# A change to a kernel

A Trainium2 kernel in raw Bass. Each change is traced through the code before it is run; then its result is given, and at the end why.

## The inputs

From the reference program:

~~~python
D_MODEL = 1024
BATCH = 1
SEQ = 256
DEPTH = 2
GRID_W = 64
HEAD_DIM = 128
ATTN_WIDTH = D_MODEL
N_HEADS = ATTN_WIDTH // HEAD_DIM
N_KV_HEADS = 2
GROUP = N_HEADS // N_KV_HEADS
KV_WIDTH = N_KV_HEADS * HEAD_DIM
Q_BLOCK = 128
ROPE_THETA = 10000.0
ROPE_HALF = HEAD_DIM // 2
POOL_WINDOWS = (2, 4, 8, 16)
N_POOL_GROUPS = 4
POOL_WIDTH = D_MODEL // 2
POOL_GROUP_DIM = POOL_WIDTH // N_POOL_GROUPS
IN_COLS = ATTN_WIDTH + 2 * KV_WIDTH + POOL_WIDTH + 2 * D_MODEL
N_PEER_HEADS = 8
PEER_QUERY_DIM = 512
SUBKEY_DIM = PEER_QUERY_DIM // 2
N_KEYS = 128
N_EXPERTS = N_KEYS * N_KEYS
PEER_TOPK = 16
TOKEN_BLOCK = 128
N_ADA = 6
EPS = 1e-6
DEPTH_2 = 4
N_MIXERS = 3
HEAD_DIM_2 = 64
ROT_DIM = HEAD_DIM_2 // 4
ROPE_THETA_2 = 500000.0
NORM_EPS = 1e-6
D_FF = 4 * D_MODEL
DIFF_HEADS = D_MODEL // (2 * HEAD_DIM_2)
DIFF_QK_WIDTH = DIFF_HEADS * 2 * HEAD_DIM_2
DIFF_V_DIM = 2 * HEAD_DIM_2
DIFF_IN = 2 * DIFF_QK_WIDTH + DIFF_HEADS * DIFF_V_DIM
DENSE_Q_BLOCK = 128
MOBA_TOPK = 3
def setup_inputs(seed=0):
    out = dict(first_inputs(seed))
    for name, value in second_inputs(seed + 1).items():
        if name != "x":
            out[name + "_2"] = value
    return out
def setup_inputs(seed=0):
    import zlib
    import numpy as np
    out = dict(_drawn_inputs(seed))
    spreads = {}
    factors = {'q_norm_w': 8.0,
     'k_norm_w': 8.0,
     'pool_scale': 2.972,
     'mlp_norm_g_2': 3.204,
     'diff_lam_q2_2': 4.059,
     'diff_subln_g_2': 3.852,
     'swa_b_in_2': 25.668,
     'swa_sinks_2': 18.377,
     'final_norm_g_2': 7.86}
    for name, (base, spread) in spreads.items():
        noise = np.random.default_rng([zlib.crc32(name.encode()), seed]).standard_normal(out[name].shape)
        drawn = base * np.exp(spread * noise) if base else spread * noise
        out[name] = __import__('jax').numpy.asarray(drawn.astype(out[name].dtype))
    for name, factor in factors.items():
        out[name] = (out[name] * factor).astype(out[name].dtype)
    return out
~~~

## The kernel

This version passes the check below. Parts that the changes do not touch are left out, as marked.

~~~python
from contextlib import ExitStack
import concourse.bass as bass
import numpy as np
from concourse import mybir
F32 = mybir.dt.float32
F32R = mybir.dt.float32r
I32 = mybir.dt.int32
U32 = mybir.dt.uint32
ALU = mybir.AluOpType
ACT = mybir.ActivationFunctionType
AX = mybir.AxisListType.X
P = 128
D = 1024
S = 256
NT = S // P
KC = D // P
UC = 512
RING = 4
# ... lines 19 to 21 left out
EPS = 1e-6
# ... lines 23 to 27 left out
NKEY = 128
# ... lines 29 to 31 left out
NSET = 4
# ... lines 33 to 105 left out
DIFF = Mixer(16, 2, 128, 2048, 2, 1, 16, 0.125, "causal")
# ... lines 107 to 113 left out
    def __init__(self, ring=RING):
        self.ring = ring
        self.unit = 0
        self.lin = 0
        self.tr = 0
        self.norm = 0
        self.xn = 0
# ... lines 121 to 125 left out
        self.slot = [0] * ring
# ... lines 127 to 138 left out
SWA_HIGH_AT = {13: 0, 15: 1, 16: 2, 17: 3}
SPREAD_AT = {3: 1, 6: 2, 9: 3}
O_HIGH_AT = {5: 0, 7: 1, 9: 2, 12: 3}
# ... lines 142 to 146 left out
    at, n = {}, [0] * RING
    for u, slot in FIRST_UNITS + LATER_UNITS:
        n[slot] += 1
        at[u] = (slot, 16 * n[slot])
    return at
UNIT_AT = unit_table()
# ... lines 153 to 160 left out
def program(nc, T, out):
    with ExitStack() as ctx:
        def sb(name, shape, dt=F32):
            return ctx.enter_context(nc.sbuf_tensor(name, shape, dt))
        def sem(name):
            return ctx.enter_context(nc.semaphore(name))
# ... lines 167 to 171 left out
        ident = cst("ident")
        x = sb("x_res", [P, NT, D])
        xn = sb("xn", [P, NT, D])
        xT_at = nc.sbuf_base
        xT = sb("xT", [P, KC, S])
        tokb_at = nc.sbuf_base
        tokb = sb("tokb", [P, NT, D])
        proj_at = nc.sbuf_base
        proj = sb("proj", [P, NT, 4096])
        ring_at = nc.sbuf_base
        ring = sb("ring", [P, RING, KC, UC])
        vbuf_at = nc.sbuf_base
        vbuf = sb("vbuf", [P, GB, D])
        rowb = sb("rowb", [P, 2, D])
        prow = sb("prow", [P, P])
        pcol = sb("pcol", [P, P])
        modc = sb("modc", [P, 48])
        cact = sb("cact", [P, KC])
        aff = sb("aff", [P, 4, KC])
        wrow = sb("wrow", [P, 4, P])
        st = sb("st", [P, 64])
        sm = sb("sm", [P, 2, NT, S])
        pr = sb("pr", [P, 2, NT, S])
# ... lines 195 to 217 left out
        lin = ctx.enter_context(nc.psum_tensor("lin", [P, 4, 512], F32))
        psT = ctx.enter_context(nc.psum_tensor("psT", [P, 2, 512], F32))
        psS = ctx.enter_context(nc.psum_tensor("psS", [P, 2, 512], F32))
        ubuf = proj[:, :, :].rearrange("p t (b d) -> p (t b) d", d=D)
        poolw = vbuf[:, 0:4, :]
        qkT = vbuf[:, 4:8, :].rearrange("p b (h s) -> p (b h) s", s=S)
        mT = pT[:, :, :, :].rearrange("p a b s -> p (a b) s")
        mixT = xn[:, 0, :].rearrange("p (g s) -> p g s", s=S)
        pool_tmp = sm[:, :, :, :].rearrange("p a b s -> p a (b s)")
        qTx = sm[:, :, :, :].rearrange("p a b s -> p (a b) s")
        skT = pT[:, 0, :, :].rearrange("p a (b k) -> p (a b) k", k=NKEY)
        x_row = psT[:, :, :].rearrange("p b n -> p (b n)")
        topb = rope_t[:, :, :].rearrange("p a (b n) -> p a b n", b=2)
        skn = ring[:, 2, 0:2, :].rearrange("p j (q d) -> p j q d", q=2)
# ... lines 232 to 269 left out
        mix_at = [[proj[:, t, 0:4 * UC].rearrange("p (k n) -> p k n", n=UC) for t in range(2)],
                  [vbuf[:, 4 + 2 * t:6 + 2 * t, :].rearrange("p b (k n) -> p (b k) n", n=UC) for t in range(2)]]
        mix_sums = modc[:, 0:4 * NMIX]
        ada_acc = rope_t[:, :, :].rearrange("p (a b) n -> p a (b n)", a=2)
# ... lines 274 to 299 left out
        def part(p, which, kind, w):
# ... lines 301 to 308 left out
        mix_ld = [sem(f"next_mix_slot_loaded{i}") for i in range(2)]
        s_par = sem("params_loaded")
        s_poolw = sem("pool_weights_loaded")
        ld = [sem(f"ring_slot_loaded{i}") for i in range(RING)]
        x_ready = sem("x_ready")
        n_sq = sem("norm_squares")
        n_rec = sem("norm_reciprocal")
        n_rstd = sem("norm_rstd")
        xn_ready = sem("xn_ready")
        tr_done = sem("transposed")
        tr_used = sem("transposes_copied")
        lin_done = sem("linear_done")
        lin_used = sem("linear_copied")
# ... lines 322 to 324 left out
        s_ada = sem("ada_done")
        acc_ready = sem("ada_partial_sums_ready")
# ... lines 327 to 336 left out
        pv_done = sem("heads_done")
        pv_used = sem("heads_copied")
        pl_mm = sem("pool_matmuls")
# ... lines 340 to 345 stand in the diff
        q_done = sem("peer_query_done")
        q_used = sem("peer_query_copied")
        ps_done = sem("peer_scores_done")
        ps_used = sem("peer_scores_copied")
        idx_ready = sem("expert_indices_ready")
        u_ld = [sem(f"u_rows_landed{i}") for i in range(GB)]
        v_ld = [sem(f"v_set_landed{i}") for i in range(NSET)]
        u_free = sem("u_buffer_free")
        v_free = sem("v_set_free")
# ... lines 355 to 393 left out
        go = sem("layer_go")
        waits_met = sem("waits_met")
        cleared = [ld, sk_ld, mix_ld, [s_par, s_wide, s_poolw, x_ready, n_sq, n_rec, n_rstd,
# ... lines 397 to 403 stand in the diff
                   achain]]
        def wait_loop(eng, s, value, alone=False):
            eng.wait_ge(s, value)
            if alone and not isinstance(value, int):
                eng.sem_inc(waits_met, 1)
        def layer_end(eng, l):
            eng.sem_inc(arrive, 1)
# ... lines 411 to 413 left out
        def _(sp):
            def unit(u, src, *free):
# ... lines 416 to 420 left out
                sp.dma_start((raw_unit(slot) if u[0] == "in" or u in FIRST_ADA else ring[:, slot, :, :].rearrange("p k n -> p (k n)"))
                             .rearrange("p (k n) -> p k n", k=KC), src).then_inc(ld[slot], 16)
# ... lines 423 to 438 left out
            for l in range(DEPTH):
# ... lines 440 to 478 left out
                sp.dma_start(poolw, T["w_pool_o"][l].rearrange("(k p) n -> p k n", p=P)).then_inc(s_poolw, 16)
                unit(("w", 0), cols_of(T["w_out"][l], 0, UC), lin_done, 8)
                unit(("w", 1), cols_of(T["w_out"][l], UC, UC))
                def query_load(h, j, first):
                    if first:
                        sp.wait_ge(*summed(10 + j))
                    else:
                        wait_loop(sp, q_done, 2 * h - 2)
                    sp.dma_start(ring[:, j, :, :], cols_of(T["w_query"][l], h * UC, UC)
# ... lines 488 to 514 stand in the diff
                        keys_load(2 * hp + j, j, False)
                sp.wait_ge(v_free, NSET * 2 * PH)
                sp.dma_start(ring[:, 0, :, :], cols_of(T["w_in"][l + 1] if l + 1 < DEPTH else T["diff_w_in_2"][0], 0, UC)).then_inc(in0_ld, 16)
                if l + 1 == DEPTH:
# ... lines 519 to 524 left out
                sp.sem_inc(go, 1)
            C = Counts(RING2)
            C.slot[0] = -1
            for i, m in enumerate(MIXERS2):
# ... lines 529 to 559 left out
                with sp.Fori(0, 3) as r:
                    for k, src in enumerate((down[2 * r], up[2 * r + 2], down[2 * r + 1], up[2 * r + 3])):
                        wait_loop(sp, lo_ready, 16 * r + NPC * (u0 + k - RING2 + 1))
                        at = (u0 + k) % RING2
# ... lines 564 to 573 left out
        def _(pe):
            def tr_group(C, srcs):
                if C.tr >= 2:
                    pe.wait_ge(tr_used, C.tr - 1)
                for n, src in enumerate(srcs):
                    mm = pe.transpose(psT[:, C.tr % 2, n * P:(n + 1) * P], src, ident)
                mm.then_inc(tr_done, 1)
                C.tr += 1
            def tr_all(C, buf):
                for k in range(0, KC, 2):
                    tr_group(C, [buf[:, t, (k + b) * P:(k + b + 1) * P] for b in range(2) for t in range(NT)])
            def norm(C):
                C.norm += 1
                C.xn += 2
                pe.wait_ge(xn_ready, C.xn)
                tr_all(C, xn)
# ... lines 590 to 599 left out
            def linear_by_k(C, lhs, kc, rhs, at):
                pair = 2 * (C.lin % 2)
                if C.lin >= 2:
                    pe.wait_ge(lin_used, C.lin - 1)
                for k in range(kc):
                    at(k)
                    for t in range(NT):
                        mm = pe.matmul(lin[:, pair + t, :], lhs[:, k, t * P:(t + 1) * P], rhs[:, k, :],
                                       start=(k == 0), stop=(k == kc - 1))
                C.lin += 1
                mm.then_inc(lin_done, 1)
# ... lines 611 to 706 left out
            def mix_sum(n, first=False):
                q = n if first else SUM_AT["mix", n]
                acc = ada_acc[:, q % 2, :]
                pe.wait_ge(pre_acc if first else acc_ready, q + 1)
                done = pre_sum if first else s_ada
                for j in range(4):
                    mm = pe.matmul(psS[:, 0, 256 + 4 * n + j:256 + 4 * n + j + 1], acc[:, j * P:(j + 1) * P],
                                   cst("iota")[:, 1:2], start=True, stop=True, skip_group_check=True)
                mm.then_inc(done, 1)
            def ada_sum(n):
                q = SUM_AT["ada", n]
                pe.wait_ge(acc_ready, q + 1)
                acc = ada_acc[:, q % 2, :]
                row = {4: psS[:, 1, :], 5: psT[:, 1, :], 10: psS[:, 1, :], 11: psS[:, 1, :]}
                if n in row:
                    mm = pe.matmul(row[n], ones, acc, start=True, stop=True)
                else:
                    for j in range(4):
                        mm = pe.matmul(psS[:, 0, 4 * n + j:4 * n + j + 1], acc[:, j * P:(j + 1) * P], ones[:, 0:1],
                                       start=True, stop=True)
                mm.then_inc(s_ada, 1)
# ... lines 728 to 730 left out
            with pe.Fori(0, DEPTH) as l:
# ... lines 732 to 736 left out
                def sums_in(n):
                    def at(p):
                        if p == 2 and 1 <= n < 5:
                            ada_sum(3 + n)
                        if p == 3 and n == 7:
                            ada_sum(8)
# ... lines 743 to 769 left out
                pe.wait_ge(lin_used, C.lin)
# ... lines 771 to 774 left out
                def token_group(g):
                    tr_group(C, [tokb[:, t, (2 * g + b) * P:(2 * g + b + 1) * P] for b in range(2) for t in range(NT)])
# ... lines 777 to 779 left out
                def heads_at(k):
                    if k % 2 == 0:
                        pe.wait_ge(tr_used, tr0 + k // 2 + 1)
                    elif k < 4:
                        token_group(2 + k // 2)
# ... lines 785 to 824 stand in the diff
                        wait_loop(pe, ps_used, h)
                        wait_loop(pe, q_used, 2 * h)
                        wait_loop(pe, sk_used, h)
# ... lines 828 to 834 stand in the diff
                    b = (2, 3, 0, 1)[part]
                    if part == 0:
                        wait_loop(pe, sk_used, h + 1)
                    if part == 2:
                        wait_loop(pe, q_used, 2 * h + 1)
                    for k in range(KC):
                        mm = pe.matmul(psS[:, 1, (b % 2) * S:(b % 2 + 1) * S], ring[:, j, k, b * P:(b + 1) * P],
                                       xT[:, k, :], start=(k == 0), stop=(k == KC - 1))
                    if part % 2:
                        mm.then_inc(q_done, 1)
                def key_scores(h):
                    wait_loop(pe, q_used, 2 * h + 2)
                    for t in range(NT):
                        for q in range(2):
                            for c in range(2):
                                mm = pe.matmul(psS[:, 1, (2 * t + q) * NKEY:(2 * t + q + 1) * NKEY],
                                               qTx[:, 2 * q + c, t * P:(t + 1) * P], skT[:, 2 * q + c, :],
                                               start=(c == 0), stop=(c == 1))
                    mm.then_inc(ps_done, 1)
                def indices_by_pair(c, cb):
                    wait_loop(pe, ri_ready, c + 1)
                    if isinstance(c, int) and c == 1:
                        pe.wait_ge(it_used, 1)
                    pe.matmul(idx_at(cb), rep_i[:, cb % 2, :], cst("g16"), start=True, stop=True,
                              skip_group_check=True).then_inc(it_done, 1)
# ... lines 860 to 866 left out
                def expert_sum(h, j, t, ahead=True, asked=False, last=False):
# ... lines 868 to 870 left out
                    for s in range(NSET):
# ... lines 872 to 879 left out
                        if not last or t == 0:
                            mm.then_inc(v_free, 1)
                        elif s == NSET - 1:
                            mm.then_inc(last_sum, 1)
                        if asked and s < 2:
                            query_rows(h + 2, j, 2 * s)
# ... lines 886 to 903 stand in the diff
                indices_by_pair(1, 1)
                with pe.Fori(0, PH // 2 - 1) as hp:
                    for j in range(2):
                        weights_by_pair(2 * hp + j, j, 0)
                        query_keys(2 * hp + 2 + j, j)
# ... lines 909 to 919 left out
            pe.transpose(psT[:, 0, 0:80], rows2[0:80, :], ident[0:80, 0:80]).then_inc(p_tr, 1)
            pe.wait_ge(p_col, 1)
            def row_groups(C, first, used=None):
                if used is None:
                    pe.wait_ge(x_ready, 1)
# ... lines 925 to 935 left out
            def linear_piece(cols, p):
                pair = 2 * (C.lin % 2)
# ... lines 938 to 951 left out
            for i, m in enumerate(MIXERS2):
                if i == 0:
                    row_groups(C, 0)
                tr0, lin0 = C.tr - 2, C.lin
# ... lines 956 to 1075 left out
        def _(act):
            chain = [0]
            def link(ins):
                chain[0] += 1
                ins.then_inc(achain, 1)
                act.wait_ge(achain, chain[0])
# ... lines 1082 to 1099 left out
            def attention(C, m, beside=None):
                for i in range(m.nsub + 2):
# ... lines 1102 to 1111 left out
                    if i < m.nsub:
# ... lines 1113 to 1120 left out
                        for t in range(NT):
                            if m.join == 1:
                                to = pr[:, g % 2, t, 0:m.keys(t)]
                            else:
                                to = pair_exp(i, t)[:, 0:m.keys(t)]
                            low = (st[:, 12 + 2 * (g % 2) + t:13 + 2 * (g % 2) + t] if m is SWA else smax[:, g % 2, t:t + 1])
                            a = act.activation(to, sm[:, g % 2, t, 0:m.keys(t)], ACT.Exp, bias=low, scale=-1.0,
                                               accum_out=esum[:, i, t:t + 1])
# ... lines 1129 to 1138 left out
            with act.Fori(0, DEPTH) as l:
# ... lines 1140 to 1143 left out
                def first_high(n, p):
                    slot, landed = UNIT_AT["in", n] if n else (0, None)
# ... lines 1146 to 1158 left out
                for n in range(8):
# ... lines 1160 to 1165 left out
                    act.wait_ge(lin_done, C.lin + 1)
                    pair = 2 * (C.lin % 2)
                    a = act.activation(proj[:, :, n * UC:(n + 1) * UC], lin[:, pair:pair + 2, :],
                                       ACT.Copy if n < 4 else ACT.Sigmoid)
                    a.then_inc(lin_used, 1)
                    C.lin += 1
                    if n == 2:
                        act.wait_ge(lin_used, 3)
                        for t in range(NT):
                            for h in range(NQ1 + NKV1):
                                i = 10 * t + h
                                a = act.activation(square_scrap(i), proj[:, t, h * P:(h + 1) * P], ACT.Square,
                                                   accum_out=st[:, 24 + i:25 + i])
                        a.then_inc(hd_sq, 1)
                    if n == 4:
                        act.wait_ge(pl_mm, 1)
                        act.activation(mT.rearrange("p a s -> p (a s)"), x_row, ACT.Copy).then_inc(pl_cp, 1)
                    if n == 5:
                        act.wait_ge(pl_mm, 2)
                        act.wait_ge(p_col, 1)
                        for g in range(NPG):
                            a = act.activation(mixT[:, g, :], psT[:, g // 2, (g % 2) * S:(g % 2 + 1) * S], ACT.Copy, scale=pcol[:, 72 + g:73 + g])
# ... lines 1188 to 1196 stand in the diff
                    for half in range(2):
                        wait_loop(act, q_done, 2 * h + half + 1)
                        lo = 2 - 2 * half
                        act.activation(qTx[:, lo:lo + 2, :].rearrange("p a s -> p (a s)"), psS[:, 1, :], ACT.Copy).then_inc(q_used, 1)
                def token_rows(t):
                    act.activation(x_row, tokb[:, t, :], ACT.Copy).then_inc(xr_ready, 1)
                def gate_exp(h, j, t):
                    cb = NT * j + t
                    wait_loop(act, idx_ready, (h - j) * 2 + cb + 1)
                    act.activation(eg[:, cb, :], tops[:, cb, :], ACT.Exp, bias=nmx[:, cb, :],
                                   accum_out=ers[:, cb, 0:1]).then_inc(gate_ready, 1)
                def hidden_gelu(h, j, t):
# ... lines 1209 to 1217 stand in the diff
                    for j in range(2):
                        hidden_gelu(2 * hp + j, j, 0)
                        token_rows(1)
                        gate_exp(2 * hp + j, j, 1)
                        query_copies(2 * hp + 2 + j)
# ... lines 1223 to 1259 left out
            def high(kind="flat", w=D):
                q0 = NPC * C.unit
                slot, landed = C.next_slot()
                high_at(slot, landed, q0, kind, w, first=(q0 == 0))
            def high_with_xT(C, gains, kind="flat", w=D):
                q0 = NPC * C.unit
                slot, landed = C.next_slot()
# ... lines 1267 to 1364 left out
        def _(dve):
            chain = [0]
            def link(ins):
                chain[0] += 1
                ins.then_inc(dchain, 1)
                dve.wait_ge(dchain, chain[0])
# ... lines 1371 to 1398 left out
            def tr_copy(C, dst, scale=None, shift=None, bank=None):
                dve.wait_ge(tr_done, C.tr + 1)
                for b in range(2):
                    src = (psT[:, C.tr % 2, :] if bank is None else bank)[:, b * S:(b + 1) * S]
                    if scale is None:
                        ins = dve.tensor_copy(dst(b), src)
                    elif shift is None:
                        ins = dve.tensor_scalar(dst(b), src, scale(b), None, ALU.mult)
                    else:
                        ins = dve.tensor_scalar(dst(b), src, scale(b), shift(b), ALU.mult, ALU.add)
                ins.then_inc(tr_used, 1)
                C.tr += 1
            def tr_all(C, scale=None, shift=None):
                for k in range(0, KC, 2):
                    tr_copy(C, lambda b: xT[:, k + b, :],
                            None if scale is None else (lambda b: scale[:, k + b:k + b + 1]),
                            None if shift is None else (lambda b: shift[:, k + b:k + b + 1]))
            def residual_unit(C, gates, n):
                dve.wait_ge(lin_done, C.lin + 1)
                pair = 2 * (C.lin % 2)
                for t in range(NT):
                    xs = x[:, t, n * UC:(n + 1) * UC]
                    tmp = xn[:, t, n * UC:(n + 1) * UC]
                    link(dve.tensor_tensor(tmp, lin[:, pair + t, :], gates[:, n * UC:(n + 1) * UC], ALU.mult))
                    ins = dve.tensor_tensor(xs, xs, tmp, ALU.add)
                ins.then_inc(lin_used, 1)
                C.lin += 1
                if n == 1:
                    dve.wait_ge(lin_used, C.lin)
                    dve.sem_inc(x_ready, 1)
                    C.x += 1
# ... lines 1430 to 1554 left out
            def first_xT(C, g):
# ... lines 1556 to 1562 left out
                dve.wait_ge(tr_used, C.tr)
                dve.sem_inc(xf_ready, 1)
# ... lines 1565 to 1568 left out
            def partial_sums(acc, w, ready, half=None):
                if half != 1:
                    link(dve.tensor_scalar(acc, w[0], cact[:, 0:1], None, ALU.mult))
                for k in {None: range(1, KC), 0: range(1, KC // 2), 1: range(KC // 2, KC)}[half]:
                    ins = dve.scalar_tensor_tensor(out=acc, in0=w[k], scalar=cact[:, k:k + 1], in1=acc,
                                                   op0=ALU.mult, op1=ALU.add)
                    if k < KC - 1:
                        link(ins)
                    else:
                        ins.then_inc(ready, 1)
            def ada_unit(n, half=None):
                q = SUM_AT["ada", n]
                slot, landed = UNIT_AT["ada", n]
                src = raw_unit(slot).rearrange("p (k n) -> p k n", k=KC)
                if half != 1:
                    dve.wait_ge(ld[slot], landed)
# ... lines 1585 to 1595 stand in the diff
                    dve.wait_ge(s_ada, SUM_AT["ada", 9] + 1)
                sums = psS[:, 0, lo:lo + 16] if a else mix_sums[:, :]
                link(dve.tensor_tensor(modc[:, lo:lo + 16], sums, pcol[:, lo:lo + 16], ALU.add))
                link(dve.tensor_scalar(aff[:, a, :], modc[:, lo + 8:lo + 16], 1.0, None, ALU.add))
                link(dve.tensor_tensor(aff[:, a, :], aff[:, a, :], pcol[:, w:w + 8], ALU.mult))
            def gate_row(a, half, src):
                dve.wait_ge(s_ada, SUM_AT["ada", 6 * a + 4 + half] + 1)
# ... lines 1603 to 1615 left out
            dve.sem_inc(x_done, 2)
            with dve.Fori(0, DEPTH) as l:
# ... lines 1618 to 1687 left out
                dve.sem_inc(qk_ready, 1)
# ... lines 1689 to 1696 left out
                    gqa_columns(C, GQA, b)
                dve.wait_ge(lin_used, C.lin)
                attention(C, GQA)
                dve.wait_ge(pv_used, C.out)
# ... lines 1701 to 1738 stand in the diff
                def top16(src, work, n, v, iu):
                    link(dve.max(v[:, 0:8], src))
                    link(dve.max_index(iu[:, 0:8], v[:, 0:8], src))
                    link(dve.match_replace(work, v[:, 0:8], src, -3e38))
                    link(dve.max(v[:, 8:16], work))
                    link(dve.max_index(iu[:, 8:16], v[:, 8:16], work))
                def topk(h, j, t):
                    for part in range(4):
                        topk_part(h, j, t, part)
# ... lines 1748 to 1754 stand in the diff
                    if part < 2:
                        q = part
                        top16(topb[:, 2 * t + q, 0, :], topb[:, 2 * t + q, 1, :], NKEY, vals[:, q, :], idxu[:, q, :])
# ... lines 1758 to 1765 left out
                    if part == 2:
                        link(dve.tensor_copy(idxf[:, :, :], idxu[:, :, :]))
                        link(dve.tensor_tensor(m(0), down(vals[:, 0, :]), along(vals[:, 1, :]), ALU.add))
                        if not (isinstance(h, int) and h < 2):
                            wait_loop(dve, v_free, h * 8 + (4 * t - 8), alone=True)
# ... lines 1771 to 1784 left out
                    dve.sem_inc(idx_ready, 1)
# ... lines 1786 to 1789 left out
                                      ALU.mult).then_inc(ri_ready, 1)
                def along8(a):
                    return a.rearrange("p (a k) -> p a k", a=1).to_broadcast([P, 8, TOPK])
# ... lines 1793 to 1799 stand in the diff
                    c = (h - j) * 2 + cb
                    wait_loop(dve, xr_ready, c + 1)
                    for k in range(TOPK):
                        n = 16 * cb + k
                        wait_loop(dve, u_ld[n % GB], l * LANDED + (h - j) * 64 + 16 * (n // GB + 1))
# ... lines 1805 to 1810 stand in the diff
                    restart_chain()
                    link(dve.reciprocal(ers[:, cb, 1:2], ers[:, cb, 0:1]))
                    wait_loop(dve, gelu_ready, c + 1)
# ... lines 1814 to 1821 left out
                def stationaries(h, j, t):
                    cb = NT * j + t
                    c = (h - j) * 2 + cb
                    if not (isinstance(h, int) and h == 0):
                        wait_loop(dve, v_free, h * 8 + 4 * t)
                    wait_loop(dve, wt_done, c + 1)
                    grid = [P, 4, 4, 32]
                    dve.tensor_tensor(wst[:, cb % 2, :, :].rearrange("p (b s) n -> p b s n", b=4),
                                      cst("m32").rearrange("p (a s n) -> p a s n", a=1, s=4).to_broadcast(grid),
# ... lines 1831 to 1843 stand in the diff
                    stationaries(j, j, t)
                with dve.Fori(1, PH // 2 - 1) as hp:
                    for j in range(2):
                        for t in range(NT):
                            dots(2 * hp + j, j, t)
# ... lines 1849 to 2130 left out
~~~

## The check

Each version is built for the chip and then run in the instruction-level simulator with its race detector on. The run must end, and the outputs must be finite and agree with the reference within bounds. A version can fail by a data race, a semaphore race, a deadlock, NaN or inf, wrong values, a read of memory that it has not written, or a refusal by the build. The simulator fills memory that was never written with NaN and refuses most reads of bytes that still belong to an earlier tile. The race detector takes semaphore waits and drains, with what follows from them, as order. Queue order serves between TensorE's matmuls and transposes, except in the row-tile case below; on another engine it does not order a compute instruction's write after an earlier compute instruction's read, whatever the distance. It also counts as data races, when nothing orders them, two engines on one PSUM bank and 32-partition quadrant, reads included; two matmuls from different row tiles of one tiling mode into one bank and quadrant; and two Pool instructions in which different Q7 cores both read or both write the same 16 partitions, the cores being counted from each operand's start partition. A wait on an engine's compute instruction covers its earlier compute instructions. Most reads of SBUF or PSUM bytes last written under another tensor's name are refused, padding included.

## Change 1, to the kernel above

~~~diff
--- before.py
+++ after.py
@@ -340,6 +340,11 @@
         pl_cp = sem("pool_copied")
         tok_ready = sem("attention_rows_ready")
         merged_ready = sem("merged_ready")
+        x0_ready = sem("first_tile_x_ready")
+        rec0_ready = sem("first_tile_reciprocal")
+        rstd0_ready = sem("first_tile_rstd")
+        ps0_done = sem("first_tile_scores_done")
+        ps0_used = sem("first_tile_scores_copied")
         sk_ld = [sem(f"sub_keys_loaded{i}") for i in range(2)]
         sk_done = sem("sub_keys_transposed")
         sk_used = sem("sub_keys_copied")
@@ -397,7 +402,7 @@
                    xn_ready, tr_done, tr_used, lin_done, lin_used, p_tr, p_col, s_ada,
                    acc_ready, qk_ready, hn_sq, hn_rs, sc_done, sc_used, sm_max,
                    ex_done, pn_done, pt_copied, pt_done, pv_done, pv_used, pl_mm, pl_cp, tok_ready,
-                   merged_ready, sk_done, sk_used, q_done, q_used, ps_done, ps_used,
+                   merged_ready, x0_ready, rec0_ready, rstd0_ready, ps0_done, ps0_used, sk_done, sk_used, q_done, q_used, ps_done, ps_used,
                    idx_ready, u_free, v_free, h_ready, xr_ready, gate_ready, gelu_ready,
                    s_m8, ri_ready, it_done, it_used, rw_ready, wt_done, wst_ready,
                    rl_done, a_done, hi_ready, lo_ready, pc_used, xh_ready, xf_ready, xl_ready, lo3_ready, hd_sq, gate_read,
@@ -488,27 +493,26 @@
                                  if isinstance(h, int) else
                                  T["w_query"][l].rearrange("(k p) (h n) -> h p k n", p=P, n=UC)[h]).then_inc(ld[j], 16)
                 def keys_load(h, j, first):
-                    if first:
-                        sp.wait_ge(lin_done, 13)
-                    else:
+                    if not first:
                         wait_loop(sp, sk_done, h - 1)
-                    sp.dma_start(skn[:, j, :, :], T["sub_keys"][l].rearrange("h q n d -> h n q d")[h]).then_inc(sk_ld[j], 16)
+                    sp.dma_start((pr if first else skn)[:, j, :, :], T["sub_keys"][l].rearrange("h q n d -> h n q d")[h]).then_inc(sk_ld[j], 16)
                 def mix_load(n, *free):
                     sp.wait_ge(*free)
                     for t in range(2):
                         sp.dma_start(mix_at[n % 2][t], cols_of(T["ada_w"][1 - l], n * UC, UC)[:, 4 * t:4 * t + 4, :]).then_inc(mix_ld[n % 2], 16)
                 mix_load(0, pv_done, GQA.nout)
                 mix_load(1, pv_done, GQA.nout)
+                for j in range(2):
+                    keys_load(j, j, True)
                 mix_load(2, acc_ready, SUM_AT["mix", 0] + 1)
                 ada(10, lin_done, 9)
                 mix_load(3, acc_ready, SUM_AT["mix", 1] + 1)
                 ada(11, lin_done, 10)
                 for j in range(2):
                     query_load(j, j, True)
-                for j in range(2):
-                    keys_load(j, j, True)
                 sp.wait_ge(s_ada, len(SUMS))
                 sp.dma_start(m8[:, :], T["consts"][:, CRES:CW]).then_inc(s_m8, 16)
+                sp.wait_ge(lin_done, 18)
                 with sp.Fori(1, PH // 2) as hp:
                     for j in range(2):
                         query_load(2 * hp + j, j, False)
@@ -785,40 +789,78 @@
                 def first_mixes(k):
                     if k == 2:
                         mix_sum(0)
+                    if k == 4:
                         mix_sum(1)
-                def last_sums(k):
-                    if k == 2:
-                        ada_sum(11)
                 for n in range(2):
                     slot, landed = UNIT_AT["o", n]
                     pe.wait_ge(ld[slot], landed)
                     linear_by_k(C, xT, KC, ring[:, slot, :, :], heads_at if n == 0 else first_mixes)
-                tr1 = C.tr
-                def first_merged(k):
-                    if k == 0:
-                        mix_sum(2)
-                        ada_sum(10)
+                def half_linear(bank, t, lhs, kc, rhs, at=None):
+                    for k in range(kc):
+                        if at is not None:
+                            at(k)
+                        mm = pe.matmul(lin[:, bank, :], lhs[:, k, t * P:(t + 1) * P], rhs[:, k, :],
+                                       start=(k == 0), stop=(k == kc - 1))
+                    C.lin += 1
+                    mm.then_inc(lin_done, 1)
+                def row_group(bank, src):
+                    for n in range(4):
+                        mm = pe.transpose(bank[:, n * P:(n + 1) * P], src(n), ident)
+                    mm.then_inc(tr_done, 1)
+                    C.tr += 1
+                def merged_rows(t):
+                    for g in range(2):
+                        pe.wait_ge(merged_ready, 2 * t + g + 1)
+                        row_group(psT[:, g, :], lambda n: tokb[:, t, (4 * g + n) * P:(4 * g + n + 1) * P])
+                def normed_rows(t, bank):
+                    C.xn += 1
+                    pe.wait_ge(xn_ready, C.xn)
+                    for g in range(2):
+                        row_group(bank(g), lambda n: xn[:, 1 - t, (4 * g + n) * P:(4 * g + n + 1) * P])
+                def rows_back(t):
+                    for g in range(2):
+                        row_group(lin[:, g, :], lambda n: xT[:, 4 * g + n, t * P:(t + 1) * P])
+                def out_columns(u):
+                    slot, landed = UNIT_AT["w", u]
+                    pe.wait_ge(ld[slot], landed)
+                    return ring[:, slot, :, :]
+                def copied_from(tr):
+                    def at(k):
+                        if k % 4 == 0:
+                            pe.wait_ge(tr_used, tr + k // 4 + 1)
+                    return at
+                def second_gate(k):
                     if k == 2:
-                        pe.wait_ge(merged_ready, 1)
-                        token_group(0)
-                        token_group(1)
-                def rest_merged(k):
-                    if k % 2 == 0:
-                        pe.wait_ge(tr_used, tr1 + k // 2 + 1)
-                    elif k == 3:
-                        pe.wait_ge(merged_ready, 2)
-                        token_group(2)
-                        token_group(3)
+                        ada_sum(11)
+                def first_query(t):
+                    for b in range(4):
+                        for k in range(KC):
+                            mm = pe.matmul(psS[:, 1, b * P:(b + 1) * P], ring[:, 0, k, b * P:(b + 1) * P],
+                                           xT[:, k, t * P:(t + 1) * P], start=(k == 0), stop=(k == KC - 1))
+                    mm.then_inc(q_done, 1)
+                def first_scores(t):
+                    pe.wait_ge(q_used, t + 1)
+                    for q in range(2):
+                        for c in range(2):
+                            mm = pe.matmul(psS[:, 1, (2 * t + q) * NKEY:(2 * t + q + 1) * NKEY],
+                                           qTx[:, 2 * q + c, t * P:(t + 1) * P], skT[:, 2 * q + c, :],
+                                           start=(c == 0), stop=(c == 1))
+                    mm.then_inc(ps_done if t else ps0_done, 1)
+                lin0, tr1 = C.lin, C.tr
                 pe.wait_ge(s_poolw, 16)
-                linear_by_k(C, mixT, 4, poolw[:, :, 0:UC], lambda k: None)
-                linear_by_k(C, mixT, 4, poolw[:, :, UC:2 * UC], first_merged)
-                for n in range(2):
-                    slot, landed = UNIT_AT["w", n]
-                    pe.wait_ge(ld[slot], landed)
-                    linear_by_k(C, xT, KC, ring[:, slot, :, :], rest_merged if n == 0 else last_sums)
+                pe.wait_ge(lin_used, lin0 - 1)
+                half_linear(0, 0, mixT, 4, poolw[:, :, 0:UC])
+                mix_sum(2)
+                half_linear(1, 0, mixT, 4, poolw[:, :, UC:2 * UC])
+                ada_sum(10)
+                pe.wait_ge(lin_used, lin0)
+                half_linear(2, 1, mixT, 4, poolw[:, :, 0:UC])
+                merged_rows(0)
+                pe.wait_ge(lin_used, lin0 + 2)
+                half_linear(0, 0, xT, KC, out_columns(0), copied_from(tr1))
+                half_linear(1, 0, xT, KC, out_columns(1), second_gate)
+                half_linear(3, 1, mixT, 4, poolw[:, :, UC:2 * UC])
                 mix_sum(3)
-                norm(C)
-                pe.wait_ge(tr_used, C.tr)
                 def query_keys(h, j):
                     wait_loop(pe, sk_ld[j], 16 if isinstance(h, int) and h < 2 else (h - j) * 8 + 16)
                     if not (isinstance(h, int) and h == 0):
@@ -828,7 +870,7 @@
                     for q in range(2):
                         for c in range(2):
                             mm = pe.transpose(psS[:, 1, (2 * q + c) * NKEY:(2 * q + c + 1) * NKEY],
-                                              skn[:, j, q, c * P:(c + 1) * P], ident)
+                                              (pr if isinstance(h, int) and h < 2 else skn)[:, j, q, c * P:(c + 1) * P], ident)
                     mm.then_inc(sk_done, 1)
                     wait_loop(pe, ld[j], (h - j) * 8 + 16 * (QBASE[j] + 1))
                 def query_rows(h, j, part):
@@ -886,18 +928,37 @@
                             query_rows(h + 2, j, 2 * s + 1)
                             if s == 1:
                                 key_scores(h + 2)
-                pe.sem_inc(v_free, NSET)
-                for h in range(2):
-                    query_keys(h, h)
-                    for half in range(2):
-                        query_rows(h, h, 2 * half)
-                        query_rows(h, h, 2 * half + 1)
-                        if h == 0:
-                            for k in range(0, KC, 4):
-                                tr_group(C, [xT[:, k + b, half * P:(half + 1) * P] for b in range(4)])
-                        elif half == 0:
-                            indices_by_pair(0, 0)
-                    key_scores(h)
+                normed_rows(0, lambda g: psT[:, g, :])
+                query_keys(0, 0)
+                pe.wait_ge(sk_used, 1)
+                pe.wait_ge(tr_used, tr1 + 4)
+                first_query(0)
+                tr2 = C.tr
+                merged_rows(1)
+                first_scores(0)
+                pe.wait_ge(lin_used, lin0 + 5)
+                rows_back(0)
+                pe.wait_ge(lin_used, lin0 + 6)
+                half_linear(2, 1, xT, KC, out_columns(0), copied_from(tr2))
+                half_linear(3, 1, xT, KC, out_columns(1))
+                pe.wait_ge(lin_done, lin0 + 8)
+                pe.sem_inc(v_free, NSET - 1)
+                indices_by_pair(0, 0)
+                pe.wait_ge(tr_used, C.tr)
+                normed_rows(1, lambda g: lin[:, g, :])
+                C.norm += 1
+                pe.wait_ge(ps0_used, 1)
+                pe.wait_ge(tr_used, C.tr)
+                first_query(1)
+                rows_back(1)
+                first_scores(1)
+                query_keys(1, 1)
+                pe.wait_ge(sk_done, 2)
+                pe.sem_inc(v_free, 1)
+                for part in range(4):
+                    query_rows(1, 1, part)
+                key_scores(1)
+                pe.wait_ge(tr_used, C.tr)
                 pe.wait_ge(lin_used, C.lin)
                 for b in range(4):
                     mm = pe.matmul(lin[:, b, :], ident, cst("zero"), start=True, stop=False, skip_group_check=True)
@@ -1188,9 +1249,16 @@
                         a.then_inc(pl_cp, 1)
                 attention(C, GQA)
                 act.activation(st[:, 11:12], cst("iota")[:, 0:1], ACT.Sqrt)
-                C.x += 1
-                act.wait_ge(tr_used, 4 + 5 + 4 + 4)
-                norm(C)
+                def norm_row(t, ready, rec, rstd):
+                    act.wait_ge(*ready)
+                    act.activation(tokb[:, t, :], x[:, t, :], ACT.Square, accum_out=st[:, t:t + 1]).then_inc(n_sq, 1)
+                    act.wait_ge(*rec)
+                    act.activation(st[:, 4 + t:5 + t], st[:, 2 + t:3 + t], ACT.Sqrt).then_inc(rstd, 1)
+                act.wait_ge(tr_used, 4 + 5 + 4 + 2)
+                norm_row(0, (x0_ready, 1), (rec0_ready, 1), rstd0_ready)
+                def first_query_copy(t):
+                    act.wait_ge(q_done, t + 1)
+                    act.activation(qTx[:, :, t * P:(t + 1) * P], psS[:, 1, :].rearrange("p (b n) -> p b n", b=4), ACT.Copy).then_inc(q_used, 1)
                 def query_copies(h):
                     wait_loop(act, sk_done, h + 1)
                     act.activation(skT.rearrange("p a k -> p (a k)"), psS[:, 1, :], ACT.Copy).then_inc(sk_used, 1)
@@ -1209,9 +1277,17 @@
                     cb = NT * j + t
                     wait_loop(act, h_ready, ((h - j) * 2 + cb) * 16 + 16)
                     act.activation(gel[:, cb, :], hdot[:, cb, :], ACT.Gelu).then_inc(gelu_ready, 1)
-                query_copies(0)
-                act.wait_ge(tr_used, 6 * KC // 2 + 1)
+                act.wait_ge(sk_done, 1)
+                act.activation(skT.rearrange("p a k -> p (a k)"), psS[:, 1, :], ACT.Copy).then_inc(sk_used, 1)
+                act.wait_ge(merged_ready, 4)
+                first_query_copy(0)
+                act.wait_ge(tr_used, 4 + 5 + 4 + 8)
                 token_rows(0)
+                norm_row(1, (x_ready, 1), (n_rec, 2), n_rstd)
+                C.norm += 1
+                C.xn += 2
+                C.x += 1
+                first_query_copy(1)
                 query_copies(1)
                 gate_exp(0, 0, 0)
                 with act.Fori(0, PH // 2 - 1) as hp:
@@ -1585,11 +1661,12 @@
                     if q >= 2:
                         dve.wait_ge(s_ada, q - 1)
                 partial_sums(ada_acc[:, q % 2, :], [src[:, k, :] for k in range(KC)], acc_ready, half)
-            def next_mix_unit(n):
+            def next_mix_unit(n, half=None):
                 q = SUM_AT["mix", n]
-                dve.wait_ge(mix_ld[n % 2], 32 * (n // 2 + 1))
-                dve.wait_ge(s_ada, q - 1)
-                partial_sums(ada_acc[:, q % 2, :], [mix_at[n % 2][k // 4][:, k % 4, :] for k in range(KC)], acc_ready)
+                if half != 1:
+                    dve.wait_ge(mix_ld[n % 2], 32 * (n // 2 + 1))
+                    dve.wait_ge(s_ada, q - 1)
+                partial_sums(ada_acc[:, q % 2, :], [mix_at[n % 2][k // 4][:, k % 4, :] for k in range(KC)], acc_ready, half)
             def mod_columns(a, w):
                 lo = 24 * a
                 if a:
@@ -1701,38 +1778,80 @@
                 tr_all(C)
                 next_mix_unit(0)
                 next_mix_unit(1)
-                def merge(n):
+                def gated(n):
                     dve.wait_ge(lin_done, C.lin + 1)
-                    pair = 2 * (C.lin % 2)
-                    half = n % 2
-                    cols = slice(half * UC, (half + 1) * UC)
-                    gc = (2048 if n < 2 else 3072) + half * UC
+                    cols = slice(n * UC, (n + 1) * UC)
                     for t in range(NT):
-                        to = tokb[:, t, cols] if n < 2 else pool_tmp[:, t, :]
-                        ins = dve.tensor_tensor(to, lin[:, pair + t, :], proj[:, t, gc:gc + UC], ALU.mult)
+                        ins = dve.tensor_tensor(tokb[:, t, cols], lin[:, 2 * n + t, :], proj[:, t, 2048 + n * UC:2048 + (n + 1) * UC], ALU.mult)
                     ins.then_inc(lin_used, 1)
                     C.lin += 1
-                    if n >= 2:
+                def merge(t, u):
+                    dve.wait_ge(lin_done, C.lin + 1)
+                    cols = slice(u * UC, (u + 1) * UC)
+                    dve.tensor_tensor(pool_tmp[:, u, :], lin[:, 2 * t + u, :], proj[:, t, 3072 + u * UC:3072 + (u + 1) * UC],
+                                      ALU.mult).then_inc(lin_used, 1)
+                    C.lin += 1
+                    dve.wait_ge(lin_used, C.lin)
+                    dve.tensor_tensor(tokb[:, t, cols], tokb[:, t, cols], pool_tmp[:, u, :], ALU.add).then_inc(merged_ready, 1)
+                def residual_row(t, u):
+                    dve.wait_ge(lin_done, C.lin + 1)
+                    cols = slice(u * UC, (u + 1) * UC)
+                    link(dve.tensor_tensor(xn[:, 1 - t, cols], lin[:, 2 * t + u, :], rowb[:, 0, cols], ALU.mult))
+                    dve.tensor_tensor(x[:, t, cols], x[:, t, cols], xn[:, 1 - t, cols], ALU.add).then_inc(lin_used, 1)
+                    C.lin += 1
+                    if u == 1:
                         dve.wait_ge(lin_used, C.lin)
-                        for t in range(NT):
-                            ins = dve.tensor_tensor(tokb[:, t, cols], tokb[:, t, cols], pool_tmp[:, t, :], ALU.add)
-                        ins.then_inc(merged_ready, 1)
-                        for k in range(4 * half, 4 * half + 4, 2):
-                            tr_copy(C, lambda b: xT[:, k + b, :])
-                merge(0)
+                        dve.sem_inc(x_ready if t else x0_ready, 1)
+                def norm_row(t):
+                    dve.wait_ge(n_sq, 2 + t + 1)
+                    link(dve.tensor_scalar(st[:, 2 + t:3 + t], st[:, t:t + 1], 1.0 / D, EPS, ALU.mult, ALU.add))
+                    link(dve.reciprocal(st[:, 2 + t:3 + t], st[:, 2 + t:3 + t]))
+                    dve.sem_inc(n_rec if t else rec0_ready, 1)
+                    dve.wait_ge(*((n_rstd, 2) if t else (rstd0_ready, 1)))
+                    dve.tensor_scalar(xn[:, 1 - t, :], x[:, t, :], st[:, 4 + t:5 + t], None, ALU.mult).then_inc(xn_ready, 1)
+                def row_columns(t, bank):
+                    for g in range(2):
+                        dve.wait_ge(tr_done, C.tr + 1)
+                        dve.tensor_copy(xT[:, 4 * g:4 * g + 4, t * P:(t + 1) * P],
+                                        bank(g).rearrange("p (k n) -> p k n", k=4)).then_inc(tr_used, 1)
+                        C.tr += 1
+                def scaled_columns(t, bank):
+                    for g in range(2):
+                        dve.wait_ge(tr_done, C.tr + 1)
+                        for n in range(4):
+                            k = 4 * g + n
+                            ins = dve.tensor_scalar(xT[:, k, t * P:(t + 1) * P], bank(g)[:, n * P:(n + 1) * P], aff[:, 1, k:k + 1],
+                                                    modc[:, 24 + k:25 + k], ALU.mult, ALU.add)
+                        ins.then_inc(tr_used, 1)
+                        C.tr += 1
+                def rows_back(t):
+                    for g in range(2):
+                        dve.wait_ge(tr_done, C.tr + 1)
+                        dve.tensor_copy(tokb[:, t, g * UC:(g + 1) * UC], lin[:, g, :]).then_inc(tr_used, 1)
+                        C.tr += 1
+                psT_bank = lambda g: psT[:, g, :]
+                lin_bank = lambda g: lin[:, g, :]
+                gated(0)
                 next_mix_unit(2)
-                ada_unit(10)
-                merge(1)
-                merge(2)
+                ada_unit(10, 0)
+                gated(1)
+                ada_unit(10, 1)
+                merge(0, 0)
+                merge(0, 1)
                 gate_row(1, 0, psS[:, 1, :])
-                merge(3)
-                ada_unit(11)
-                residual_unit(C, rowb[:, 0, :], 0)
-                next_mix_unit(3)
+                ada_unit(11, 0)
+                row_columns(0, psT_bank)
+                merge(1, 0)
+                ada_unit(11, 1)
+                next_mix_unit(3, 0)
+                residual_row(0, 0)
+                next_mix_unit(3, 1)
                 gate_row(1, 1, psS[:, 1, :])
-                residual_unit(C, rowb[:, 0, :], 1)
-                norm(C)
-                tr_all(C, aff[:, 1, :], modc[:, 24:32])
+                residual_row(0, 1)
+                norm_row(0)
+                scaled_columns(0, psT_bank)
+                merge(1, 1)
+                row_columns(1, psT_bank)
                 dve.wait_ge(s_ada, len(SUMS))
                 link(dve.tensor_copy(mix_sums[:, :], psS[:, 0, 256:256 + 4 * NMIX]))
                 dve.sem_inc(u_free, GB)
@@ -1748,7 +1867,11 @@
                 def topk_part(h, j, t, part):
                     cb = NT * j + t
                     restart_chain()
-                    if t == 0 and part == 0:
+                    if isinstance(h, int) and h == 0 and part == 0:
+                        dve.wait_ge(ps_done if t else ps0_done, 1)
+                        link(dve.tensor_copy(topb[:, 2 * t:2 * t + 2, 0, :], psS[:, 1, 2 * t * NKEY:(2 * t + 2) * NKEY].rearrange("p (a n) -> p a n", n=NKEY)))
+                        dve.sem_inc(ps_used if t else ps0_used, 1)
+                    elif t == 0 and part == 0:
                         wait_loop(dve, ps_done, h + 1)
                         link(dve.tensor_copy(topb[:, :, 0, :], psS[:, 1, :].rearrange("p (a n) -> p a n", n=NKEY)))
                         dve.sem_inc(ps_used, 1)
@@ -1793,7 +1916,7 @@
                 def take_indices(c, cb):
                     wait_loop(dve, it_done, c + 1)
                     dve.tensor_copy(eidxT[:, cb % 4, :], idx_at(cb)).then_inc(it_used, 1)
-                def dots(h, j, t, ahead=True, ranked=True, plan=None):
+                def dots(h, j, t, ahead=True, ranked=True, plan=None, rows_after=None):
                     if plan is None:
                         plan = [[(h + 1, 1 - j, t, part)] if ranked else [] for part in range(4)]
                     cb = NT * j + t
@@ -1805,6 +1928,8 @@
                         dve.tensor_tensor_reduce(ubuf[:, n % GB, :], ubuf[:, n % GB, :], x_row, 1.0, 0.0,
                                                  ALU.mult, ALU.add, hdot[:, cb, k:k + 1]).then_inc(h_ready, 1)
                         if k in (3, 7, 11):
+                            if rows_after == k:
+                                rows_back(1)
                             for part in plan[k // 4]:
                                 topk_part(*part)
                     wait_loop(dve, gate_ready, c + 1, alone=True)
@@ -1831,13 +1956,18 @@
                                       w_at(cb).rearrange("p (b s n) -> p b s n", b=4, s=4).to_broadcast(grid),
                                       ALU.mult).then_inc(wst_ready, 1)
                 dve.wait_ge(s_m8, 16)
-                for t in range(NT):
-                    for k in range(0, KC, 4):
-                        tr_copy(C, lambda b: tokb[:, t, (k + 2 * b) * P:(k + 2 * b + 2) * P])
                 topk(0, 0, 0)
+                rows_back(0)
+                residual_row(1, 0)
                 take_indices(0, 0)
-                dots(0, 0, 0, plan=[[(0, 0, 1, 0), (0, 0, 1, 1)], [(0, 0, 1, 2), (0, 0, 1, 3)],
-                                    [(1, 1, 0, 0), (1, 1, 0, 1)], [(1, 1, 0, 2), (1, 1, 0, 3)]])
+                residual_row(1, 1)
+                norm_row(1)
+                C.norm += 1
+                C.xn += 2
+                C.x += 1
+                scaled_columns(1, lin_bank)
+                dots(0, 0, 0, plan=[[], [(0, 0, 1, 0), (0, 0, 1, 1)], [(0, 0, 1, 2), (0, 0, 1, 3)],
+                                    [(1, 1, 0, 0), (1, 1, 0, 1), (1, 1, 0, 2), (1, 1, 0, 3)]], rows_after=7)
                 stationaries(0, 0, 0)
                 for j, t in ((0, 1), (1, 0), (1, 1)):
                     dots(j, j, t)
~~~

### Trace

1. Hunks in order.
   - Semaphores: `x0_ready`, `rec0_ready`, `rstd0_ready`, `ps0_done` and `ps0_used` are new and appear in `cleared`.
   - SP: the first two key loads go to `pr` instead of `skn`. `lin_done, 13` is replaced by one `lin_done, 18` before the loop.
   - PE: the merge, w_out, norm and first query are split by token tile, over lin banks 0 to 3, psT and psS bank 1. `v_free` is released as 3 + 1.
   - ACT: per-tile `norm_row` and `first_query_copy`.
   - DVE: mix unit halves, per-tile merge/residual/norm/columns, topk for head 0 by tile, and `rows_after=7` in `dots`.

2. Is `pr` free when SP writes keys? `mix_load(0, pv_done, GQA.nout)` precedes it, so PE has finished the heads and with them the probabilities. PE waits `sk_ld[j]` 16 and reads `pr` for h < 2, under the same name as the DMA. `skn` lies in ring slot 2. Its first load now is h=2, after `lin_done` 18, when no w_out matmul remains.

3. lin numbering. Eight in units plus two o units give lin0 = 10. PE issues:
   - L10 bank 0 (t0 pool), L11 bank 1, L12 bank 2 (t1 pool)
   - L13 bank 0 (w0 t0), L14 bank 1 (w1 t0)
   - L15 bank 3 (t1 pool)
   - L16 bank 2 (w0 t1), L17 bank 3 (w1 t1)

   DVE consumes merge(0,0) bank 0 at 11, merge(0,1) bank 1 at 12, merge(1,0) bank 2 at 13, residual(0,0) bank 0 at 14, residual(0,1) bank 1 at 15, merge(1,1) bank 3 at 16, residual(1,0) bank 2 at 17 and residual(1,1) bank 3 at 18. The orders agree. SP's 18 is reachable.

4. Bank reuse in lin. L10 waits `lin_used` 9 (gated(0) read banks 0, 1). L12 waits 10 (banks 2, 3). L13 waits 12, so both merges of tile 0 have read. L15 writes bank 3, free since 10. `rows_back(0)` writes banks 0 and 1 after 15. L16 waits 16, which is merge(1,1). `normed_rows(1)` waits for all `tr_used`. The second `rows_back` follows another such wait. The closing zero matmuls wait both `tr_used, C.tr` and `lin_used, C.lin`.

5. Transpose counts. Before: 4+5+4 = 13. merged_rows(0) gives 15, normed_rows(0) 17, merged_rows(1) 19, rows_back(0) 21, normed_rows(1) 23, rows_back(1) 25. DVE copies row_columns(0), scaled(0), row_columns(1), rows_back(0), scaled(1), rows_back(1), the same order. ACT's Square into `tokb[:,0]` waits 15. `token_rows(0)` waits 21, after which PE writes psT no more in this stretch, since later groups use `lin`. psT between groups: L13 waits tr1+2 before normed_rows(0), and PE waits tr1+4 before merged_rows(1).

6. Does a sum deadlock? The order on both sides is mix0, mix1, mix2, ada10, ada11, mix3. `mix_sum(1)` at k=4 of o1 needs `next_mix_unit(1)`, done before gated(0). `ada_sum(10)` after L11 needs `ada_unit(10,1)`, which follows gated(1) and needs only o1. `ada_sum(11)` inside L14 needs `ada_unit(11,1)`. Before that come row_columns(0), whose transposes precede L13, and merge(1,0), which needs L12. `mix_sum(3)` needs the half issued after residual(0,0), that is L13, already issued. No cycle.

7. psS bank 1. ada_sum(11) overwrites row 10 only after its `acc_ready`, behind gate_row(1,0) on DVE. query_keys(0,0) skips its waits for h=0. Is gate_row(1,1)'s read over? That read precedes norm_row(0), and normed_rows(0) waited `xn_ready` 3, so it is over. After that, `sk_used` 1 precedes first_query(0), `q_used` 1 precedes first_scores(0), `ps0_used` 1 precedes first_query(1), `q_used` 2 precedes first_scores(1), and `ps_used` 1 precedes query_keys(1,1). Each overwrite sits behind its reader.

8. The `ps_used` 1 increment is now inside `dots(0,0,0)` after k=7. Can PE and DVE wait on each other? At k=7 DVE first does rows_back(1), whose transposes PE issued before query_keys(1,1), then part 0 needs `ps_done` 1 from first_scores(1), also earlier. At k=11 head 1 needs `ps_done` 2. PE reaches key_scores(1) through ACT's query_copies(1), which comes before gate_exp on ACT. `proj` gives eight u buffers, and `u_free` GB permits k=0..7 without dots. The Pool code that orders u and v gathers is left out, so whether a v gather for set 3 could block an early u gather is not printed.

9. `v_free`. The first 3 come after `lin_done` 18, so `poolw` and ring units are read. `vbuf` 4..7 was read by mix unit 3, ordered through mix_sum(3). The fourth comes after `sk_done` 2, which also covers the transposes of `xn` and `pr`. The total is still 4, so `h*8+4t` and the final count hold. The set addresses are left out.

10. `sm` as `pool_tmp` and as `qTx`: ACT writes qTx only after `merged_ready` 4, the last merge's add. Does merge(1,0) overwrite `pool_tmp[:,0]` while merge(0,0)'s add still reads? merge(0,1) waits `lin_used` 12, whose increment is on a later DVE instruction than that add, which covers it. For `pool_tmp[:,1]`, chain links lie between.

11. `xn`. mixT is `xn[:,0]`, and L10, L11, L12 and L15 read it. Tile 0's residual and norm therefore use `xn[:,1]`. Tile 1's use `xn[:,0]` after `lin_done` 17. residual(0,1) waits `lin_used` before norm_row(0) overwrites its temporary.

12. xT. row_columns(0) overwrites o input after `lin_done` 11. scaled(0) overwrites tile 0 after 15, when L13 and L14 are complete. row_columns(1) touches tile 1 only, read next by L16 and L17. scaled(1) comes after 18. first_query(1) waits all copies. The slices in `normed_rows`, `rows_back` and `first_query` are 128 wide and match the four-block layout of `qTx`.

13. Counts. `n_sq` goes 3, 4 against waits 2+t+1. `xn_ready` goes 3, 4. `x_ready` is still incremented once, and `n_rec` and `n_rstd` once more on tile 1. `q_done` is 2 after head 0 and 4 after head 1, so query_load(2)'s wait for 2 means ring slot 0 is fully read. `tokb[:,1]`: ACT's Square ends before DVE's rows_back(1), by `n_sq` 4. token_rows(1) follows `h_ready` 16, later than that copy on DVE.

14. `mix_sums` now is written before scaled_columns(1) reads `modc[:,24:32]`. mod_columns adds 16 columns of it, so it spans columns 0..15 and does not touch the shift columns. `topb` over `rope_t` follows `s_ada` all, so `ada_acc` is no longer read.

15. `m8` is loaded on `s_ada` complete, which now comes before L16, L17 and tile 1's residual. Its storage is left out, as is the scratch `m(0)` of topk, which could matter now that `pr` holds live keys. Nothing printed shows an overlap.

16. Weighing: every printed count, bank and reader closes. The riskiest new access is the early partial release of v sets beside keys in `pr` and rows in `xn`. It is closed by `pe.wait_ge(sk_done, 2)` before the fourth increment, provided the unseen set map matches. The forecast is a pass, with the unseen aliases as the remaining doubt.

Verdict before the run: it passes the check (chance of passing: 77 in 100).

### Result

The version passed the check. It also gave the right result on a Trainium2 chip.

## Why change 1 passed

A near version failed with a data race:

~~~text
RaceCondition: Single-core race (core 0)
WRITE(pr) without proper synchronization with prior op READ(pr) which is PE instruction #787, but this WRITE is only synchronized with PE instructions through #786. The current op is SDMA packets on SWDGE queue 0 (qPoolDynamic) engines 0,1,2,3,4,5,6,7,8,9,10,11,12,13,14,15 (#39 on engine 0).
Prior Instruction I-1762 :  PE Matmult wait:S[sub_keys_copied]>=1 out=[dt.float32@psS_set+512:[[1024, 128], [1, 128]]] in=[dt.float32@const_set:[[4136, 128], [1, 128]], dt.float32@pr_set+512:[[1024, 128], [1, 128]]] start_tensor_calc=True stop_tensor_calc=True is_transpose=True tile_size=(128, 128) tile_position=(0, 0) 
[cut]
~~~

From that version to this one:

~~~diff
--- before.py
+++ after.py
@@ -942,4 +942,5 @@
                 half_linear(2, 1, xT, KC, out_columns(0), copied_from(tr2))
                 half_linear(3, 1, xT, KC, out_columns(1))
+                pe.wait_ge(lin_done, lin0 + 8)
                 pe.sem_inc(v_free, NSET - 1)
                 indices_by_pair(0, 0)
@@ -953,4 +954,5 @@
                 first_scores(1)
                 query_keys(1, 1)
+                pe.wait_ge(sk_done, 2)
                 pe.sem_inc(v_free, 1)
                 for part in range(4):
~~~

It could most easily have broken where PE hands over the last v set. `query_keys(1, 1)` transposes the sub-keys out of `pr`, and then `pe.sem_inc(v_free, 1)` admits the Pool gather. That increment is a sequencer operation. The PSUM page says a sequencer-only instruction waits for earlier ones to be dispatched, not completed, so the increment alone proves nothing about the transposes. `pe.wait_ge(sk_done, 2)` does: `mm.then_inc(sk_done, 1)` sits on the last transpose, and a wait on an engine's compute instruction covers its earlier compute instructions.

The near version has the increment without that wait. Its message names a `WRITE(pr)` on `qPoolDynamic` against PE #787, a transpose reading `pr_set+512`. That is slot j = 1, and its wait `sub_keys_copied>=1` fits h = 1. The write was ordered only through #786. This fits the printed code: PE's earlier waits, such as the one on `ps_used`, prove its work up to `first_scores(1)` and nothing of the new transposes.

The message also shows that a Pool gather lands in `pr`, which the printed lines leave out. The hazard would be real on a chip; the near version's chip behaviour is not run.

The trace in hindsight. The forecast was right. Step 9, repeated in step 16, decided it: the fourth `v_free` increment follows `sk_done` 2, which covers the transposes of `pr`.

Step 8 is false in "At k=11 head 1 needs `ps_done` 2". With `plan[k // 4]`, k = 11 runs (0,0,1,2) and (0,0,1,3). Head 1 stands in `plan[3]`, which the printed loop never reaches; its place is left out. The argument about PE and ACT order still holds.

Steps 8, 9 and 15 rested on left-out lines: the Pool gathers, the v set map, and the storage of `m8` and `m(0)`. The pass settles that none of these fails here, and the near message shows that a Pool gather writes `pr`.

To carry over. When a change places live data in a buffer that a later DMA refills, check that the freeing `sem_inc` on the PE queue stands behind a wait that covers the last matmul or transpose that reads it, or behind an explicit drain.
